# A change to a kernel

A Trainium2 kernel in raw Bass. Each change is traced through the code before it is run; then its result is given, and at the end why.

## The inputs

From the reference program:

~~~python
D_MODEL = 1024
BATCH = 1
SEQ = 512
DEPTH = 2
N_MIXERS = 2
PLE_DIM = 256
ATT_HEADS = 16
ATT_HEAD_DIM = 64
ATT_WIDTH = ATT_HEADS * ATT_HEAD_DIM
QUERY_BLOCK = 128
REC_HEADS = 8
REC_KEY_DIM = 128
REC_VAL_DIM = 128
REC_WIDTH = REC_HEADS * REC_KEY_DIM
REC_VWIDTH = REC_HEADS * REC_VAL_DIM
CHUNK = 64
N_ATT_LAYERS = (DEPTH + 1) // 2
N_REC_LAYERS = DEPTH // 2
EPS = 1e-6
DEPTH_2 = 1
HEAD_DIM = 64
N_HEADS_A = 8
N_HEADS_B = 8
WIDTH_A = N_HEADS_A * HEAD_DIM
WIDTH_B = N_HEADS_B * HEAD_DIM
ROPE_DIM = HEAD_DIM // 4
ROPE_THETA = 500000.0
IDX_HEADS = 8
IDX_DIM = 64
TOPK_MAX = 256
BLOCK_Q = 128
D_FF = 4 * D_MODEL
IN_SPLITS = (WIDTH_A, WIDTH_A, WIDTH_A,
             WIDTH_B, WIDTH_B, WIDTH_B,
             IDX_HEADS * IDX_DIM, IDX_DIM,
             IDX_HEADS,
             D_MODEL, D_MODEL)
IN_COLS = sum(IN_SPLITS)
_drawn_inputs = setup_inputs
def setup_inputs(seed=0):
    out = dict(first_inputs(seed))
    for name, value in second_inputs(seed + 1).items():
        if name != "x":
            out[name + "_2"] = value
    return out
def setup_inputs(seed=0):
    import zlib
    import numpy as np
    out = dict(_drawn_inputs(seed))
    spreads = {}
    factors = {'b_ada_2': 4.807, 'g_post_mix_2': 3.677, 'g_pre_ffn_2': 3.712, 'g_post_ffn_2': 3.82}
    for name, (base, spread) in spreads.items():
        noise = np.random.default_rng([zlib.crc32(name.encode()), seed]).standard_normal(out[name].shape)
        drawn = base * np.exp(spread * noise) if base else spread * noise
        out[name] = __import__('jax').numpy.asarray(drawn.astype(out[name].dtype))
    for name, factor in factors.items():
        out[name] = (out[name] * factor).astype(out[name].dtype)
    return out
~~~

## The kernel

This version passes the check below. Parts that the changes do not touch are left out, as marked.

~~~python
from contextlib import ExitStack
import numpy as np
import concourse.bass as bass
from concourse import mybir
P = 128
T = 512
TT = T // P
D = 1024
KT = D // P
G = 512
HD = 64
NEG = -3.0e38
EPS = 1e-6
TOPK = min(256, T // 4)
# ... lines 15 to 22 left out
F32 = mybir.dt.float32
F32R = mybir.dt.float32r
I32 = mybir.dt.int32
# ... lines 26 to 32 left out
def out_stages(l, extra):
    return [(f"outa{l}", "DDDD", 2, 0, 0), (f"pt{l}", "DD", 0, 0, 0), *extra, (f"outb{l}", "DDDD", 2, 0, 0),
            (f"mid{l}", MID, 2, 0, 0), (f"pg{l}", "A" * 8, 4, 8, 0)]
STAGES = [
    ("tv0", TV, 2, 0, 0), ("v0", "AAAA", 2, 0, 0), ("fl0", "A", 0, 0, 0), ("q0", "A" * 8, 4, 0, 0), ("ka0", "AAAA", 2, 0, 0),
    ("ada_a", "A", 0, 0, 0), ("kb0", "AAAA", 2, 0, 0), ("ada_b", "A", 0, 0, 0), ("g0", "", 4, 0, 0),
    *out_stages(0, [("modt", "A", 0, 0, 0)]),
    ("tv1", TV, 2, 0, 0), ("v1", "AAAA", 2, 0, 0), ("fq1", "A" * 16, 8, 8, 0), ("g1", "", 4, 0, 0), ("at1", "A" * 8, 0, 8, 8),
    *out_stages(1, []),
    ("tv2", TV, 2, 0, 0), ("qi2", "AAAAAAADDDAA", 2, 4, 0), ("vb2", "AAAAAAA" * 4, 2, 0, 0), ("qka2", "A" * 16, 4, 8, 0),
    ("b2", "A" * 8, 4, 0, 0), ("ga2", "", 4, 0, 0), ("gb2", "", 4, 0, 0), ("merge2", "A" * 16, 4, 16, 8),
# ... lines 44 to 52 left out
SLOTS = 3
def stk(i, e, u):
    return 6 * i + 2 * (2 - u) + e + 1
class Chain:
    def __init__(self, eng, sem):
        self.eng, self.sem, self.n = eng, sem, 0
    def mark(self, ins):
        self.n += 1
        ins.then_inc(self.sem, 1)
    def wait(self):
        self.eng.wait_ge(self.sem, self.n)
    def after(self, ins):
        self.mark(ins)
        self.wait()
def build(nc, a):
    ctx = ExitStack()
    with ctx:
        def sb(name, shape, dt=F32):
            return ctx.enter_context(nc.sbuf_tensor(name, shape, dt))
# ... lines 72 to 81 stand in the diff
        y_at = nc.sbuf_base
        yh = sb("yh", [P, KT, T], F32R)
        yl_at = nc.sbuf_base
        yl = sb("yl", [P, KT, T], F32R)
        wk = nc.alloc_sbuf_tensor_at("work_hi", [P, KT, T], F32, offset=y_at)
        wl = nc.alloc_sbuf_tensor_at("work_lo", [P, KT, T], F32, offset=yl_at)
        raw, wh, wlo = [], [], []
        for s in range(SLOTS):
            raw_at = nc.sbuf_base
            raw.append(sb(f"w_raw{s}", [P, 4, G]))
            wlo.append(nc.alloc_sbuf_tensor_at(f"w_lo{s}", [P, 4, G], F32R, offset=raw_at))
            wh.append(sb(f"w_hi{s}", [P, 4, G], F32R))
        beside_h = [x[:, :, :].rearrange("p a (b c) -> p (a b) c", b=2) for x in wh]
        beside_l = [x[:, :, :].rearrange("p a (b c) -> p (a b) c", b=2) for x in wlo]
        beside_r = [x[:, :, :].rearrange("p a (b c) -> p (a b) c", b=2) for x in raw]
        ev = sb("ev", [P, 4, T])
        grow = sb("gain_row", [P, D])
        mask = sb("causal_mask", [P, T])
        ident = sb("ident", [P, P])
        small = sb("small_columns", [P, P])
# ... lines 102 to 106 left out
        lbc = sb("lb_cols", [P, 6, KT])
        stat = sb("stat", [P, 64])
        stat2 = sb("stat2", [P, 32])
        sel_neg = sb("head_select_neg", [P, 16], F32R)
        m8 = sb("max8", [P, 8])
        one = sb("one", [P, 1])
        perm = slot["D"][:, 3072:3200]
        rope = [slot["D"][:, 2048:2560], slot["D"][:, 2560:3072]]
        dup, perm_dup = slot["D"][:, 3200:3328], slot["D"][:, 3328:3456]
        wki = slot["B"][:, 2 * D:3 * D].rearrange("p (k n) -> p k n", k=KT)
        wki_h = nc.alloc_sbuf_tensor_at("w_ki_hi", [P, KT, P], F32R, offset=at["B"] + 12288)
        wki_l = nc.alloc_sbuf_tensor_at("w_ki_lo", [P, KT, P], F32R, offset=at["B"] + 8192)
        ki_raw = feat["A"][:, 7, :]
        idx_r = [feat["B"][:, j, :] for j in range(4)]
        ada_w = [wk[:, 0:4, :], wk[:, 4:8, :], wl[:, 0:4, :]]
        ada_acc = [wl[:, j, :] for j in range(4, 8)] + [ev[:, j, :] for j in range(4)] + [feat["D"][:, j, :] for j in range(4)]
        msum = ev[:, 0, 0:48]
        tok_p = slot["C"][:, 0:1024].rearrange("p (t d) -> p t d", t=TT)
        junk = [slot["C"][:, 2048 + D * j:3072 + D * j] for j in range(2)]
        mod_rows = slot["C"][0:48, 1024:1152]
        p_h = nc.alloc_sbuf_tensor_at("p_hi", [P, 2, T], F32R, offset=at["D"])
        p_l = nc.alloc_sbuf_tensor_at("p_lo", [P, 2, T], F32R, offset=at["D"] + 4096)
        g_row, s_row = slot["B"][:, 0:D], slot["B"][:, D:2 * D]
        g_row3, s_row3 = slot["A"][:, 0:D], slot["A"][:, D:2 * D]
        wfl = slot["B"][:, 3 * D:4 * D].rearrange("p (k n) -> p k n", k=KT)
        wfl_h = nc.alloc_sbuf_tensor_at("w_fl_hi", [P, KT, P], F32R, offset=at["B"] + 4096)
        wfl_l = nc.alloc_sbuf_tensor_at("w_fl_lo", [P, KT, P], F32R, offset=at["B"] + 8192)
        tri, ones, strict, strict_neg = (grow[:, j * P:j * P + P] for j in range(4))
        stk_sp = [[feat["A"][:, 3 * e + u, :] for u in range(3)] for e in range(2)]
# ... lines 136 to 142 stand in the diff
        r_f2 = wk[:, 0:4, :].rearrange("p a (b c) -> p (a b) c", b=2)
        r_tree = wl[:, 0:4, :].rearrange("p a (b c) -> p (a b) c", b=2)
# ... lines 145 to 150 stand in the diff
        top_s = [[ev[:, e, :], ev[:, 2 + e, :], wl[:, 4 + e, :]] for e in range(2)]
        top_p = [[wk[:, 4 + 2 * j + e, :] for j in range(2)] for e in range(2)]
        nmax, esum, rsum = stat[:, 16:24], stat[:, 48:56], stat[:, 56:64]
        ps = ctx.enter_context(nc.psum_tensor("banks", [P, 8, 512], F32))
        w_landed = [sem(f"w_landed{s}") for s in range(SLOTS)]
        w_split, w_ready, w_free = sem("w_split"), sem("w_ready"), sem("w_free")
        bank_full, free = sem("bank_full"), {"A": sem("free_act"), "D": sem("free_dve")}
        ev_free, hi_done = sem("ev_free"), sem("hi_done")
        const_in, late_in = sem("const_in"), sem("late_in")
        dve_self, act_self = sem("dve_self"), sem("act_self")
        stored = sem("stored")
        S = {}
        def sg(name):
            if name not in S:
                S[name] = sem(name)
            return S[name]
        def emptied(n):
            return free[WHO[n]], WHO[:n + 1].count(WHO[n])
        def cols(w, c0, n=G, k0=0, kn=4):
            return w[k0 * P:(k0 + kn) * P, c0:c0 + n].rearrange("(k p) n -> p k n", p=P)
# ... lines 171 to 180 left out
        def _(sp):
# ... lines 182 to 191 left out
            def load_groups(w, n, c0=0):
                for g in range(n):
                    load(cols(w, c0 + g * G))
                    load(cols(w, c0 + g * G, k0=4))
            def load_beside(w, c0):
                for t in range(4):
                    s = slot_of()
                    sp.dma_start(beside_r[s], cols(w, c0 + t * 256, 256, kn=KT)).then_inc(w_landed[s], 16)
# ... lines 200 to 219 left out
            for c0 in (2 * D, 2 * D + G, D, D + G, 0, G):
                load_groups(win1, 1, c0)
# ... lines 222 to 245 left out
        def _(pool):
            for c in range(CHUNKS):
                s, kn = c % SLOTS, rows_of_chunk(c)
                pool.wait_ge(w_split, c + 1)
                for k in range(kn):
                    ins = pool.tensor_tensor(wlo[s][:, k, :], raw[s][:, k, :], wh[s][:, k, :].bitcast(F32), ALU.subtract)
                ins.then_inc(w_ready, 1)
        @block.tensor
        def _(pe):
# ... lines 255 to 259 left out
            def three(out, s, k, act_h, act_l, ak, m, feature_major, start, stop):
                cut = slice(m * P, m * P + P)
                if feature_major:
                    w_h, w_l, x_h, x_l = wh[s][:, k, cut], wlo[s][:, k, cut], act_h[:, ak, :], act_l[:, ak, :]
# ... lines 264 to 266 left out
                w_h, w_l, x_h, x_l = wh[s][:, k, :], wlo[s][:, k, :], act_h[:, ak, cut], act_l[:, ak, cut]
# ... lines 268 to 270 left out
            def group(n, c, feature_major, act_h=xh, act_l=xl, a0=0, chunks=2, kn=4, ready=None, tile_ready=None):
                for ch in range(chunks):
                    pe.wait_ge(w_ready, c + (ch + 1))
                    for m in range(4):
# ... lines 275 to 287 left out
                        elif m == 3:
                            mm.then_inc(w_free, 1)
            def group_by_halves(n, c, act_h, act_l, tile_ready=None):
                for half in range(2):
                    for ch in range(2):
                        if half == 0:
                            pe.wait_ge(w_ready, c + (ch + 1))
                        for m in (2 * half, 2 * half + 1):
# ... lines 296 to 304 left out
                        if half == 1:
                            pe.drain().then_inc(w_free, 1)
            def groups(name, count, kinds, skip=0, **kw):
                n0, c0 = BASE[name][0] + 4 * skip, BASE[name][1] + 2 * skip
                for g in range(count):
                    group(n0 + 4 * g, c0 + 2 * g, kinds, **kw)
# ... lines 311 to 350 left out
            def beside(x, tile, k):
                c = BASE[x][1] + tile // 2
                cut = slice(tile % 2 * P, tile % 2 * P + P)
                if k == 0:
                    pe.wait_ge(sg(x + "_free"), tile + 1)
                    pe.wait_ge(w_ready, c + 1)
                w_h, w_l = beside_h[c % SLOTS][:, k, cut], beside_l[c % SLOTS][:, k, cut]
                pe.matmul(ps[:, 7, :], w_h, xh[:, k, :], start=k == 0, stop=False)
                pe.matmul(ps[:, 7, :], w_h, xl[:, k, :], start=False, stop=False)
                mm = pe.matmul(ps[:, 7, :], w_l, xh[:, k, :], start=False, stop=k == 7)
                if k == 7:
                    mm.then_inc(sg(x + "_full"), 1)
                    if tile % 2:
                        pe.drain().then_inc(w_free, 1)
# ... lines 365 to 367 left out
            def attention(x, pairs, bias, side, probs, turned, q_of, k_of, v_of):
                steps, per = 4 * pairs, pairs // 2
                for t in range(steps + 3):
                    if t < steps:
# ... lines 372 to 376 left out
                        for e in range(2):
                            hs = slice(HD * e, HD * e + HD)
# ... lines 379 to 381 left out
                        if bias:
                            for e in range(2):
                                hs = slice(HD * e, HD * e + HD)
                                pe.matmul(banks[e], sel_neg[hs, 2 * i + e:2 * i + e + 1].broadcast_to([HD, P]), bias_k[hs, 0:kw],
# ... lines 386 to 406 left out
                    if t < steps:
                        for k in SPREAD[per][t % per]:
                            beside(side, t // per, k)
# ... lines 410 to 438 left out
            attention("fox", 8, True, "g0", fox_s, fox_p, lambda i: feat["A"][:, i, :], lambda i: feat["B"][:, i, :],
                      lambda j, hd: tok["C"][:, j, HD * hd:HD * hd + HD])
            def out_and_ple(l):
# ... lines 442 to 454 left out
                groups(f"outb{l}", 1, False, act_h=yh, act_l=yl)
                n0, c0, _, _ = BASE[f"mid{l}"]
                pe.wait_ge(*emptied(BASE[f"pt{l}"][0] + 1))
                for half in range(2):
                    group(n0 + 8 * half, c0 + half, False, act_h=p_h, act_l=p_l, chunks=1, kn=2)
                    for t in (2 * half, 2 * half + 1):
                        turn(n0 + MID_T[t], t, h, (sg(f"post{l}"), t + 1))
                groups(f"pg{l}", 1, False, tile_ready=lambda m: emptied(n0 + MID_T[m] + 1))
                group_by_halves(BASE[f"pg{l}"][0] + 4, BASE[f"pg{l}"][1] + 2, xh, xl)
            out_and_ple(0)
            norm_and_values("tv1", sg("tv1_xn"))
            groups("v1", 1, False)
            groups("fq1", 4, True)
# ... lines 468 to 485 stand in the diff
                            beside("g1", 2 * i + unit // 8, unit % 8)
                if i > 0:
                    pe.wait_ge(sg("rec_out"), 2 * i)
                for e in range(2):
                    pe.wait_ge(sg("kd_ready"), 2 * i + (e + 1))
                    for j in range(TT - 1):
                        mm = pe.transpose(ps[:, 3 + e, j * P:j * P + P], k_[e][:, j * P:j * P + P], ident[:, :])
                    mm.then_inc(sg("kd_turned"), 1)
                for e in range(2):
                    v0 = (2 * i + e) * P
                    pe.wait_ge(sg("kd_copied"), 2 * i + (e + 1))
                    for j in range(TT - 1):
                        cut = slice(j * P, j * P + P)
                        mm = pe.matmul(ps[:, 5 + e, cut], r_kt[e][:, cut], tok["D"][:, j, v0:v0 + P], start=True, stop=True)
# ... lines 500 to 506 stand in the diff
                        if j > 0:
                            pe.wait_ge(sg("state"), 6 * i + (3 * e + j))
                            mm = pe.matmul(ps[:, 3 + e, cut], q_[e][:, cut], r_st[e][j - 1], start=False, stop=True)
                    mm.then_inc(sg("rec_full"), 1)
            pe.wait_ge(sg("g1_free"), 9)
            transposes("at1", tok["D"], (sg("o_normed"), 1))
            out_and_ple(1)
            norm_and_values("tv2", sg("tv2_xn"))
            def permuted(n, m, matrix, src):
                pe.wait_ge(*emptied(m))
                wait_bank(n)
                pe.matmul(bank(n), matrix, src, start=True, stop=True).then_inc(bank_full, 1)
            def rope_group(n, c):
                group(n, c, True)
                for m in range(4):
                    permuted(n + 4 + m, n + m, perm, ev[:, m, :])
# ... lines 523 to 532 left out
            permuted(n + 5, n, perm, ev[:, 0, :])
            permuted(n + 6, n + 1, perm, ev[:, 1, :])
# ... lines 535 to 540 left out
            permuted(n + 10, n + 2, perm, ev[:, 2, :])
            permuted(n + 11, n + 3, perm, ev[:, 3, :])
            n, c, _, _ = BASE["vb2"]
            for m in range(TT):
# ... lines 545 to 557 left out
                for q in range(1, TT):
# ... lines 559 to 561 left out
                    for e in range(2):
                        hs = slice(HD * e, HD * e + HD)
                        pe.matmul(bank(n + 2 * q + e - 1)[:, 0:kw], feat["A"][hs, m, q * P:q * P + P], ki_raw[hs, 0:kw],
                                  start=True, stop=True).then_inc(bank_full, 1)
                n += 7
            n0, c0, u0, _ = BASE["qka2"]
            for g in range(2):
                rope_group(n0 + 8 * g, c0 + 2 * g)
            n0, c0, _, _ = BASE["b2"]
            for g in range(2):
                group(n0 + 4 * g, c0 + 2 * g, True)
# ... lines 573 to 579 left out
            for i in range(4):
                qs, ks = feat["D"][:, i, :], feat["D"][:, 4 + i, :]
                for unit in range(4):
                    beside("gb2", 2 * i, unit)
                for j in reversed(range(TT)):
                    for e in range(2):
                        hs, u = slice(HD * e, HD * e + HD), STK_UNIT[j][0]
                        if i > 0:
                            pe.wait_ge(sg("stk_att"), stk(i - 1, e, u))
                        mm = pe.matmul(unit_bank(e, j, j), ks[hs, j * P:j * P + P], qs[hs, j * P:T], start=True, stop=True)
                        if j < 3:
                            mm.then_inc(sg("stk_z"), 1)
                for unit in range(4, 11):
                    beside("gb2", 2 * i + unit // 8, unit % 8)
                for j in reversed(range(TT)):
                    for e in range(2):
                        hs = slice(HD * e, HD * e + HD)
                        pe.wait_ge(sg("stk_sp"), stk(i, e, STK_UNIT[j][0]))
                        pe.matmul(unit_bank(e, j, j), ks[hs, j * P:j * P + P], qs[hs, j * P:T], start=True, stop=False)
# ... lines 599 to 605 left out
                for unit in range(11, 16):
                    beside("gb2", 2 * i + 1, unit % 8)
                if i > 0:
                    pe.wait_ge(sg("stk_out"), i)
                for j in range(TT):
                    for e in range(2):
                        hs, v0 = slice(HD * e, HD * e + HD), G + i * P + HD * e
                        u, o = STK_UNIT[j]
                        pe.wait_ge(sg("stk_att"), stk(i, e, u))
                        mm = pe.matmul(ps[hs, 6, j * P:T], tok["C"][:, j, v0:v0 + HD], stk_at[e][u][:, o:o + (TT - j) * P],
# ... lines 616 to 619 left out
            n0, c0, _, _ = BASE["merge2"]
            for g in range(4):
                group(n0 + 4 * g, c0 + g, True, act_h=yh, act_l=yl, a0=4 * (g % 2), chunks=1)
# ... lines 623 to 627 left out
            def half_of(half, m, ch):
                cut, s, w = slice(2 * half * P, 2 * half * P + 2 * P), (c + ch) % SLOTS, slice(m * P, m * P + P)
                out = bank(n0 + 8 + m)[:, cut]
                for k in range(4):
                    pe.matmul(out, wh[s][:, k, w], xh[:, 4 * ch + k, cut], start=ch == 0 and k == 0, stop=False)
                    pe.matmul(out, wh[s][:, k, w], xl[:, 4 * ch + k, cut], start=False, stop=False)
                    mm = pe.matmul(out, wlo[s][:, k, w], xh[:, 4 * ch + k, cut], start=False, stop=ch == 1 and k == 3)
# ... lines 635 to 659 left out
        def _(act):
            A = Chain(act, act_self)
            highs = [0]
            def high(c):
# ... lines 664 to 668 left out
                act.activation(wh[s][:, 0:kn, :], raw[s][:, 0:kn, :], ACT.Copy).then_inc(w_split, 1)
            def high_after(name, d=0):
                high(BASE[name][1] + d + 2)
            def empty(n, dst, func=ACT.Copy, **kw):
                act.wait_ge(bank_full, n + 1)
                act.activation(dst, ps[:, n % 8, :], func, **kw).then_inc(free["A"], 1)
            def empty_to_ev(n, u, func=ACT.Copy, **kw):
                act.wait_ge(ev_free, u + 1)
                empty(n, ev[:, u % 4, :], func, **kw)
            squares = []
            def square(name, src, total, to=None):
# ... lines 680 to 682 left out
                to = (junk[j % 2] if to is None else to)[:, 0:src.shape[1]]
# ... lines 684 to 694 left out
            def turned(name, n, t):
                for b in range(2):
                    act.wait_ge(bank_full, n + b + 1)
                    act.activation(xh[:, 4 * b:4 * b + 4, t * P:t * P + P], ps[:, (n + b) % 8, :].rearrange("p (k c) -> p k c", k=4),
                                   ACT.Copy).then_inc(sg(name + "_hi"), 1)
# ... lines 700 to 725 left out
            def out_and_ple(l):
# ... lines 727 to 739 left out
                for k in range(2):
                    act.wait_ge(bank_full, n + k + 1)
                    act.activation(p_h[:, k, :], ps[:, (n + k) % 8, :], ACT.Copy).then_inc(sg(f"pt{l}_hi"), 1)
                if l == 0:
                    n = BASE["modt"][0]
                    act.wait_ge(bank_full, n + 1)
                    act.activation(mod_rows, ps[0:48, n % 8, 0:P], ACT.Copy).then_inc(free["A"], 1)
# ... lines 747 to 756 left out
                for half in range(2):
                    for m in range(TT):
                        empty(n0 + 8 * half + m, token_dst("A", half)(m))
                    high_after(f"mid{l}", half)
                    for t in (2 * half, 2 * half + 1):
# ... lines 762 to 774 left out
                def square_of_half(m):
                    half, t = divmod(m, 4)
                    act.wait_ge(sg(f"pg{l}_h"), m + 1)
                    c = (28 if half else 8) + t
                    square(name, h[:, t, half * G:half * G + G], stat[:, c:c + 1])
# ... lines 780 to 799 left out
            def beside(x, tile, dst):
                act.wait_ge(sg(x + "_full"), tile + 1)
                act.activation(dst, ps[:, 7, :], ACT.Copy).then_inc(sg(x + "_free"), 1)
            def attention(x, pairs, side, probs, turned, emptied):
                steps, per = 4 * pairs, pairs // 2
                for t in range(steps + 2):
# ... lines 806 to 815 left out
                    if t >= 2:
                        b = t - 2
                        kw = (b % 4 + 1) * P
                        for e in range(2):
# ... lines 820 to 822 left out
                            act.activation(turned[e][b % 2][:, 0:kw], ps[:, 4 + e, 0:kw], ACT.Copy).then_inc(sg(x + "_evac"), 1)
            def gate_of_fox(tile):
                g, th = feat["A"][:, tile, :], feat["B"][:, tile, :]
                act.wait_ge(sg("g0_full"), tile + 1)
                act.activation(g, ps[:, 7, :], ACT.Copy, scale=0.5).then_inc(sg("g0_free"), 1)
                act.wait_ge(sg("g0_free"), tile + 2)
                act.activation(th, g, ACT.Tanh).then_inc(sg("g0_tanh"), 1)
            act.dma_start(ident[:, :], a["c_ident"]).then_inc(const_in, 16)
# ... lines 831 to 833 left out
            act.dma_start(mask[:, :], a["c_mask"]).then_inc(late_in, 16)
            act.dma_start(grow[:, :], a["norm_post"][0].partition_broadcast(P)).then_inc(sg("grow0"), 16)
            act.wait_ge(const_in, 48)
            A.after(act.activation(stat[:, 40:48], c_col, ACT.Silu))
            act.sem_inc(sg("c_silu"), 1)
            act.preload_act_table_set("sqrt_and_others")
            for t in range(TT):
                act.wait_ge(sg(f"x_in{t}"), 16)
                square("tv0", h[:, t, :], stat[:, 8 + t:9 + t], to=tok["A"][:, t, :])
# ... lines 843 to 854 left out
            A.after(act.activation(feat["B"][:, 7, :], feat["B"][:, 6, :], ACT.Abs))
            A.after(act.activation(feat["B"][:, 7, :], feat["B"][:, 7, :], ACT.Exp, scale=-1.0))
            act.activation(feat["B"][:, 7, :], feat["B"][:, 7, :], ACT.Ln, bias=1.0).then_inc(sg("fl_ln"), 1)
            empty_groups("q0", 2, lambda m: feat["A"][:, m, :], scale=HD ** -0.5)
            act.wait_ge(sg("fox_bias"), 1)
            empty_groups("ka0", 1, lambda m: feat["B"][:, m, :])
            for name, c0, c1 in (("ada_a", 0, 32), ("ada_b", 32, 48)):
                n = BASE[name][0]
                act.wait_ge(bank_full, n + 1)
                act.activation(msum[:, c0:c1], ps[:, n % 8, c0:c1], ACT.Copy).then_inc(free["A"], 1)
                if c0 == 0:
                    empty_groups("kb0", 1, lambda m: feat["B"][:, 4 + m, :])
            act.sem_inc(sg("g0_free"), 1)
            attention("fox", 8, "g0", fox_s, fox_p, gate_of_fox)
            act.wait_ge(sg("lb_sub"), 1)
            act.activation(lbc[:, 3:5, :], lbc[:, 3:5, :], ACT.Exp).then_inc(sg("lb_exp"), 1)
            out_and_ple(0)
            empty_groups("v1", 1, lambda m: tok["D"][:, m, G:D])
            n0, _, u0, _ = BASE["fq1"]
            for m in range(8):
                if m % 4 == 0:
                    high_after("fq1", m // 2)
                empty_to_ev(n0 + m, u0 + m, ACT.Sigmoid)
                if m % 4 == 3:
                    high_after("fq1", m // 2)
# ... lines 880 to 889 stand in the diff
                    act.activation(r_kt[e], ps[:, 3 + e, 0:384], ACT.Copy).then_inc(sg("kd_copied"), 1)
                for e in range(2):
                    act.wait_ge(sg("rec_full"), 2 * i + (e + 3))
                    for j in range(TT):
                        act.activation(r_junk[:, (4 * e + j) % 2 * P:(4 * e + j) % 2 * P + P], ps[:, 3 + e, j * P:j * P + P],
                                       ACT.Square, accum_out=stat2[:, i * 8 + 4 * e + j:i * 8 + 4 * e + j + 1])\
                           .then_inc(sg("junk"), 1)
                        act.wait_ge(sg("junk"), 8 * i + (4 * e + j + 1))
                    act.activation(tok["D"][:, :, (2 * i + e) * P:(2 * i + e + 1) * P],
                                   ps[:, 3 + e, :].rearrange("p (t d) -> p t d", t=TT), ACT.Copy).then_inc(sg("rec_out"), 1)
            gated("at1", gate1, scale=ocol[:, 0:1])
            out_and_ple(1)
            act.dma_start(rope[0], a["c_cos"]).then_inc(sg("rope_in"), 16)
            act.dma_start(rope[1], a["c_sin"]).then_inc(sg("rope_in"), 16)
            act.dma_start(slot["D"][:, 3072:3456], a["c_perm"]).then_inc(sg("rope_in"), 16)
# ... lines 905 to 918 left out
            for m, b in enumerate((5, 6, 10, 11)):
                empty(n + b, feat["A"][:, m, :])
            n = BASE["vb2"][0]
            for m in range(TT):
# ... lines 923 to 925 left out
                for j in range(6):
# ... lines 927 to 931 left out
                    act.activation(idx_r[b % 4][:, 0:kw], ps[:, (n + 7 * m + j + 1) % 8, 0:kw], ACT.Relu).then_inc(free["A"], 1)
# ... lines 933 to 940 left out
            act.sem_inc(sg("ga2_free"), 1)
            attention("top", 4, "ga2", top_s, top_p, lambda tile: beside(
                "ga2", tile, feat["A"][:, tile, :] if tile < 2 else feat["B"][:, GATE_A[tile], :]))
            for k in range(KT):
                src = feat["A"][:, GATE_A.index(k), :] if GATE_A.index(k) < 2 else feat["B"][:, k, :]
# ... lines 946 to 993 left out
            for half in range(2):
                for m in (2 * half, 2 * half + 1):
                    square_of_bank("outb2", BASE["outb2"][0] + m, stat[:, 4 + m:5 + m])
                    root("outb2", stat[:, 12 + m:13 + m], stat[:, 4 + m:5 + m], stat[:, m:m + 1])
                if half == 0:
# ... lines 999 to 1026 left out
            for m in range(8):
                half, t = divmod(m, 4)
                act.wait_ge(*emptied(n + m))
                square("post3", tok["B"][:, t, half * G:half * G + G], stat[:, 4 * half + t:4 * half + t + 1])
# ... lines 1031 to 1037 left out
        def _(dve):
            V = Chain(dve, dve_self)
            dve.sem_inc(ev_free, 4)
# ... lines 1041 to 1052 left out
            def inverse_roots(dst, x, minus_half, y2):
                V.mark(dve.tensor_scalar(minus_half, x, -0.5, None, ALU.mult))
                V.after(dve.tensor_scalar(dst.bitcast(I32), x.bitcast(I32), -0.5, float(0x5F3759DF), ALU.mult, ALU.add))
# ... lines 1056 to 1059 left out
            def unit_rows(name, t, g, s=None):
# ... lines 1061 to 1064 left out
                dve.sem_inc(sg(name + "_xn"), 1)
# ... lines 1066 to 1075 left out
            def gain_of_second_half(l, m):
                n = BASE[f"outb{l}"][0] + m
                dve.wait_ge(sg(f"outb{l}_squared"), m + 1)
                V.mark(dve.tensor_tensor(tok["B"][:, m, G:D], ps[:, n % 8, :], grow[:, G:D], ALU.mult))
                dve.wait_ge(sg(f"outb{l}_root"), m + 1)
                V.wait()
# ... lines 1082 to 1089 left out
            def gated(name, gate):
                n0, _, u0, s0 = BASE[name]
                for m in range(8):
                    dve.wait_ge(sg(name + "_silu"), m + 1)
                    dve.wait_ge(*emptied(n0 + m))
                    e = ev[:, (u0 + m) % 4, :]
                    V.after(dve.tensor_tensor(e, e, gate(m), ALU.mult))
                    split_tile(e, s0 + m, Y, m).then_inc(ev_free, 1)
            def out_and_ple(l):
# ... lines 1099 to 1110 left out
                def add_gated(m):
                    half, t = divmod(m, 4)
                    dve.wait_ge(*emptied(n0 + m))
                    e = ev[:, (u0 + m) % 4, :]
                    hh = h[:, t, half * G:half * G + G]
                    V.after(dve.tensor_tensor(e, e, tok["A"][:, t, half * G:half * G + G], ALU.mult))
                    V.after(dve.tensor_tensor(hh, hh, e, ALU.add))
                    dve.sem_inc(ev_free, 1)
                    dve.sem_inc(sg(f"pg{l}_h"), 1)
# ... lines 1120 to 1126 left out
                if l:
# ... lines 1128 to 1130 left out
                    dve.sem_inc(sg("ki_split"), 1)
# ... lines 1132 to 1173 left out
            def gated_output_of_fox(i):
                g, w = feat["A"][:, i, :], feat["B"][:, i, :]
# ... lines 1176 to 1179 left out
                dve.sem_inc(sg("fox_out"), 1)
# ... lines 1181 to 1186 left out
            def modulation():
                dve.wait_ge(sg("c_silu"), 1)
                for n in range(12):
                    acc = ada_acc[n]
                    for c in (2 * n, 2 * n + 1):
# ... lines 1192 to 1199 left out
                        dve.sem_inc(sg("ada_used"), 1)
                    dve.sem_inc(sg("ada_acc"), 1)
# ... lines 1202 to 1210 left out
                dve.sem_inc(sg("mod_ready"), 1)
            def forget_bias():
# ... lines 1213 to 1222 left out
                dve.sem_inc(sg("fox_bias"), 1)
# ... lines 1224 to 1237 left out
            dve.sem_inc(sg("fl_split"), 1)
# ... lines 1239 to 1254 left out
            V.after(dve.tensor_scalar(lbc[:, 5, :], lbc[:, 0, :], -1.0, None, ALU.mult))
            n0, _, u0, _ = BASE["fq1"]
            for m in range(8):
                dve.wait_ge(*emptied(n0 + m))
                e = ev[:, (u0 + m) % 4, :]
                V.mark(dve.tensor_scalar(feat["B"][:, m, :], e, lbc[:, 0, m:m + 1], lbc[:, 1, m:m + 1], ALU.mult, ALU.add))
                V.after(dve.tensor_scalar(feat["C"][:, m, :], e, lbc[:, 5, m:m + 1], lbc[:, 0, m:m + 1], ALU.mult, ALU.add))
                dve.sem_inc(ev_free, 1)
                below = feat["B"][:, m, :]
                for w in (2, 4, 8, 16, 32, 64, 128):
                    pairs_ = below.rearrange("p (n c) -> p n c", c=2)
                    out = r_f2[:, m, :] if w == 2 else r_tree[:, m, TREE[w]:TREE[w] + T // w]
                    V.after(dve.tensor_tensor(out.unsqueeze(2), pairs_[:, :, 0:1], pairs_[:, :, 1:2], ALU.mult))
# ... lines 1268 to 1276 stand in the diff
                    dve.wait_ge(sg("lev_used"), 16 * i + (2 * s + e - 1))
                    if s == 1:
                        V.after(dve.tensor_tensor(q_[e], q_[e], feat["B"][:, 2 * i + e, :], ALU.mult))
                        dve.sem_inc(sg("lev_qk"), 1)
                        return
# ... lines 1282 to 1305 stand in the diff
                        u = ps[:, 5 + e, j * P:j * P + P]
                        if j == 0:
                            V.after(dve.tensor_copy(r_st[e][0], u))
                        else:
                            V.after(dve.scalar_tensor_tensor(out=r_st[e][j], in0=r_st[e][j - 1],
                                                             scalar=r_tree[:, 2 * i + e, TREE[128] + j:TREE[128] + j + 1],
                                                             in1=u, op0=ALU.mult, op1=ALU.add))
                        dve.sem_inc(sg("state"), 1)
            dve.wait_ge(sg("rec_out"), 8)
            root = wk[:, 0, 0:32]
            V.after(dve.tensor_scalar(stat2[:, 0:32], stat2[:, 0:32], 1.0 / P, EPS, ALU.mult, ALU.add))
            inverse_roots(root, stat2[:, 0:32], wk[:, 0, 32:64], wk[:, 0, 64:96])
            o4 = slot["D"][:, :].rearrange("p (t h d) -> p t h d", t=TT, h=8)
            r4 = root.rearrange("p (h t) -> p t h", t=TT)
            for t in range(TT):
                V.after(dve.tensor_tensor(o4[:, t], o4[:, t], r4[:, t, :].unsqueeze(2).broadcast_to([P, 8, P]), ALU.mult))
            dve.sem_inc(sg("o_normed"), 1)
            gated("at1", gate1)
            out_and_ple(1)
            dve.wait_ge(sg("rope_in"), 48)
            def rope_tile(n, u, dst):
                dve.wait_ge(*emptied(n))
                e = ev[:, u % 4, :]
                V.mark(dve.tensor_tensor(dst, dst, rope[1], ALU.mult))
                V.mark(dve.tensor_tensor(e, e, rope[0], ALU.mult))
                V.wait()
                V.after(dve.tensor_tensor(dst, dst, e, ALU.add))
                dve.sem_inc(ev_free, 1)
            n, _, u, _ = BASE["qi2"]
            ki_sin, turned = feat["A"][:, 4, :], ps[:, (n + 9) % 8, :].rearrange("p (t c) -> p t c", t=TT)
            dve.wait_ge(bank_full, n + 10)
            V.mark(dve.tensor_tensor(ki_raw, ps[:, (n + 7) % 8, :], rope[0], ALU.mult))
            V.mark(dve.tensor_tensor(ki_sin, ps[:, (n + 8) % 8, :], rope[1], ALU.mult))
            V.after(dve.tensor_scalar(stat2[:, 0:32].rearrange("p (t h) -> p t h", t=TT), turned[:, :, 64:72], ISCALE, None, ALU.mult))
            dve.sem_inc(free["D"], 3)
            V.after(dve.tensor_tensor(ki_raw, ki_raw, ki_sin, ALU.add))
            dve.sem_inc(sg("ki_ready"), 1)
            def index_sums(m):
                for j in range(6):
# ... lines 1345 to 1352 left out
                    dve.sem_inc(sg("idx_acc"), 1)
            for m, b in enumerate((5, 6, 10, 11)):
                rope_tile(n + b, u + m, feat["A"][:, m, :])
# ... lines 1356 to 1358 left out
            tw, eq = slot["A"][:, 0:512], slot["A"][:, 512:1024]
# ... lines 1360 to 1387 left out
            dve.sem_inc(sg("gb2_free"), 1)
            def diagonals(x, u):
                return x.rearrange("p (a c) -> p a c", a=2)[:, :, 0:P] if u == 2 else x[:, 0:P].unsqueeze(1)
            def each(mask_, u):
                return mask_.unsqueeze(1).broadcast_to([P, 2 if u == 2 else 1, P])
            for i in range(4):
                dve.wait_ge(sg("gb2_full"), 2 * i + 1)
                dve.tensor_copy(ev[:, 0, :] if i == 0 else feat["D"][:, i - 1, :], ps[:, 7, :]).then_inc(sg("gb2_free"), 1)
                units = [(e, u) for u in (2, 1, 0) for e in range(2)]
                for e, u in units:
# ... lines 1398 to 1402 left out
                    dve.sem_inc(sg("stk_sp"), 1)
# ... lines 1404 to 1407 left out
                if i == 3:
                    for j in range(2):
                        dve.tensor_copy(feat["D"][:, 3 + 4 * j, :], ev[:, j, :]).then_inc(sg("gb2_moved"), 1)
                dve.wait_ge(sg("gb2_full"), 2 * i + 2)
                dve.tensor_copy(ev[:, 1, :] if i == 0 else feat["D"][:, i + 3, :], ps[:, 7, :]).then_inc(sg("gb2_free"), 1)
# ... lines 1413 to 1417 left out
            for g in range(4):
                for m in range(4):
# ... lines 1420 to 1422 left out
                    e, ya = ev[:, (u0 + 4 * g + m) % 4, :], feat["B"][:, GATE_A[k], :]
# ... lines 1424 to 1430 left out
                    dve.sem_inc(ev_free, 1)
# ... lines 1432 to 1448 left out
            def squared_relu(n, u, s, i):
                for m in range(4):
                    dve.wait_ge(*emptied(n + m))
                    e = ev[:, (u + m) % 4, :]
# ... lines 1453 to 1474 left out
                V.after(dve.tensor_tensor(tok["D"][:, t, 0:G], tok["B"][:, t, 0:G], grow[:, 0:G], ALU.mult))
            for t in range(TT):
                m = 4 + t
                y = tok["B"][:, t, G:D]
                dve.wait_ge(bank_full, n + m + 1)
                dve.tensor_tensor(y, y, ps[:, (n + m) % 8, :], ALU.add).then_inc(free["D"], 1)
                dve.wait_ge(*emptied(n + m))
                V.mark(dve.tensor_tensor(tok["D"][:, t, G:D], y, grow[:, G:D], ALU.mult))
                dve.wait_ge(sg("post3_root"), t + 1)
                V.after(dve.reciprocal(stat[:, 12 + t:13 + t], stat[:, 12 + t:13 + t]))
                dve.scalar_tensor_tensor(out=h[:, t, :], in0=tok["D"][:, t, :], scalar=stat[:, 12 + t:13 + t], in1=h[:, t, :],
                                         op0=ALU.mult, op1=ALU.add).then_inc(sg("final"), 1)
def constants():
# ... lines 1488 to 1499 stand in the diff
    freq = np.float32(500000.0) ** (-np.arange(0, 16, 2, dtype=np.float32) / np.float32(16))
    ang = pos[:, None] * freq[None, :].astype(np.float32)
    cos, sin = np.cos(ang).astype(np.float32), np.sin(ang).astype(np.float32)
    fcos, fsin, perm = np.ones((P, T), np.float32), np.zeros((P, T), np.float32), np.zeros((P, 3, P), np.float32)
    for base in (0, 64):
        for f in range(8):
            fcos[base + f] = fcos[base + 8 + f] = cos[:, f]
            fsin[base + f], fsin[base + 8 + f] = -sin[:, f], sin[:, f]
            perm[base + 8 + f, 0, base + f] = perm[base + f, 0, base + 8 + f] = 1.0
# ... lines 1509 to 1515 stand in the diff
    return np.asarray(v, np.float32).reshape(-1, P).T
def packed(x):
    sel, b_f, w_f = np.zeros((P, 16), np.float32), np.zeros(P, np.float32), np.zeros((D, P), np.float32)
    for r in range(0, P, 32):
        sel[r:r + 16] = np.eye(16, dtype=np.float32)
        b_f[r:r + 16] = x["att_b_f"][0]
        w_f[:, r:r + 16] = x["att_w_in"][0][:, 4 * D:4 * D + 16]
    parts = [x["b_ada_2"][0], x["c_2"][0], x["g_pre_mix_2"][0], x["g_post_mix_2"][0], x["g_pre_ffn_2"][0], x["g_post_ffn_2"][0],
             x["rec_lb"], x["rec_out_norm"][0], b_f]
    small = np.concatenate([columns(v) for v in parts] + [sel, np.full((P, 6), EPS, np.float32)], axis=1)
    w_f = w_f.reshape(KT, P, P).transpose(1, 0, 2).reshape(P, KT * P)
    w_ki = np.zeros((D, P), np.float32)
    w_ki[:, 0:72] = x["w_in_2"][0][:, 7 * G:7 * G + 72]
    w_ki = w_ki.reshape(KT, P, P).transpose(1, 0, 2).reshape(P, KT * P)
    return {"c_small": np.ascontiguousarray(small), "c_w_fl": np.ascontiguousarray(w_f), "c_w_ki": np.ascontiguousarray(w_ki)}
INPUTS = ["x", "p", "norm_pre", "norm_post", "att_w_in", "att_w_out", "rec_w_in", "rec_w_out", "ple_w_proj", "ple_w_gate",
          "w_ada_2", "w_in_2", "w_up_a_2", "w_up_b_2", "w_out_2", "w_ff1_2", "w_ff2_2"]
def kernel(**inputs):
# ... lines 1534 to 1536 left out
    arrays = {name: np.ascontiguousarray(inputs[name]) for name in INPUTS}
    arrays.update(constants())
    arrays.update(packed({name: np.asarray(x) for name, x in inputs.items()}))
    aps = {name: nc.dram_tensor(name + "_dram", x.shape, mybir.dt.from_np(x.dtype), kind="ExternalInput").ap()
           for name, x in arrays.items()}
    aps["out"] = nc.dram_tensor("out_dram", (1, T, D), F32, kind="ExternalOutput").ap()
# ... lines 1543 to 1545 left out
~~~

## The check

Each version is built for the chip and then run in the instruction-level simulator with its race detector on. The run must end, and the outputs must be finite and agree with the reference within bounds. A version can fail by a data race, a semaphore race, a deadlock, NaN or inf, wrong values, a read of memory that it has not written, or a refusal by the build. The simulator fills memory that was never written with NaN and refuses most reads of bytes that still belong to an earlier tile.

## Change 1, to the kernel above

~~~diff
--- before.py
+++ after.py
@@ -72,10 +72,10 @@
         def sem(name):
             return ctx.enter_context(nc.semaphore(name))
         h = sb("h", [P, TT, D])
-        slot, at = {}, {}
-        for x in "ABCD":
-            at[x] = nc.sbuf_base
-            slot[x] = sb(f"slot_{x}", [P, 4096])
+        slots_at = nc.sbuf_base
+        slots = sb("slots", [P, 4 * 4096])
+        at = {x: slots_at + 4 * 4096 * j for j, x in enumerate("ABCD")}
+        slot = {x: slots[:, 4096 * j:4096 * j + 4096] for j, x in enumerate("ABCD")}
         feat = {x: slot[x][:, :].rearrange("p (k t) -> p k t", k=KT) for x in "ABCD"}
         tok = {x: slot[x][:, :].rearrange("p (t d) -> p t d", t=TT) for x in "ABCD"}
         xh, xl = sb("xh", [P, KT, T], F32R), sb("xl", [P, KT, T], F32R)
@@ -136,7 +136,7 @@
         stk_at = [[feat["A"][:, 6, :], feat["A"][:, 7, :], slot["C"][:, 0:G]],
                   [slot["C"][:, j * D:j * D + G] for j in (1, 2, 3)]]
         isc = slot["A"][:, 2048:3328]
-        level = ev[:, 0:2, :].rearrange("p a (l s) -> p (a l) s", l=4).bitcast(I32)
+        level = ev[:, 0, 0:192].rearrange("p (l s) -> p l s", l=6).bitcast(I32)
         r_sc = [wk[:, 4 + e, :] for e in range(2)]
         def gate1(tile):
             return wk[:, 6 + tile, :] if tile < 2 else feat["A"][:, tile - 2, :]
@@ -145,6 +145,7 @@
         r_kt = [wl[:, 4 + e, 0:384] for e in range(2)]
         r_st = [[wl[:, 4 + e, 384:512]] + [wl[:, 6, (2 * e + j) * P:(2 * e + j + 1) * P] for j in range(2)] for e in range(2)]
         r_junk = wl[:, 7, 0:2 * P]
+        r_near = [wl[:, 7, (2 + e) * P:(3 + e) * P] for e in range(2)]
         bias_k = nc.alloc_sbuf_tensor_at("bias_k", [P, T], F32R, offset=at["D"] + 2048 * 4)
         fox_s = [[ev[:, e, :], ev[:, 2 + e, :], feat["D"][:, 5 + e, :]] for e in range(2)]
         fox_p = [[feat["D"][:, 2 * j + e, :] for j in range(2)] for e in range(2)]
@@ -468,18 +469,23 @@
             all_banks_free("at1")
             pe.sem_inc(sg("rec_full"), 2)
             pe.wait_ge(sg("f_ready"), KT)
-            pe.wait_ge(sg("lev_kept"), 2)
+            pe.wait_ge(sg("r_cleared"), 1)
             for i in range(4):
                 q_, k_ = [feat["A"][:, 2 * i + e, :] for e in range(2)], [feat["C"][:, 2 * i + e, :] for e in range(2)]
                 for s in range(8):
                     for e in range(2):
                         if s > 0:
                             pe.wait_ge(sg("lev_qk"), 14 * i + (2 * s + e - 1))
-                        if s > 0 or i > 0:
-                            pe.wait_ge(sg("lev_kept"), 16 * i + (2 * s + e + 1))
+                        if 0 < s < 7:
+                            pe.wait_ge(sg("lev_kept"), 12 * i + (2 * s + e - 1))
+                        elif s == 7 or i > 0:
+                            pe.wait_ge(sg("far_kept"), 4 * i + (e + 1 if s == 7 else e - 1))
+                        w = max(32, 1 << s - 1) if s else 32
                         for j in range(TT):
-                            cut = slice(j * P, j * P + P)
-                            mm = pe.matmul(ps[:, e, cut], k_[e][:, cut], q_[e][:, cut], start=True, stop=True)
+                            for b in range(0, P, w if s < 6 else 2 * w):
+                                ks, qs = j * P + b, j * P + b + (w if s > 5 else 0)
+                                mm = pe.matmul(ps[b:b + w, e, j * w:j * w + w], k_[e][:, ks:ks + w], q_[e][:, qs:qs + w],
+                                               start=True, stop=True)
                         mm.then_inc(sg("lev_used"), 1)
                         u = 2 * s + e
                         for unit in [u] if u < 8 else [] if u == 8 else [u - 1] if u < 15 else [14, 15]:
@@ -500,7 +506,8 @@
                     mm.then_inc(sg("state_add"), 1)
                 for e in range(2):
                     v0 = (2 * i + e) * P
-                    pe.wait_ge(sg("lev_kept"), 16 * i + (e + 17))
+                    pe.wait_ge(sg("near_out"), 2 * i + (e + 1))
+                    pe.wait_ge(sg("far_kept"), 4 * i + (e + 3))
                     for j in range(TT):
                         cut = slice(j * P, j * P + P)
                         mm = pe.matmul(ps[:, 3 + e, cut], r_sc[e][:, cut], tok["D"][:, j, v0:v0 + P], start=True, stop=j == 0)
@@ -880,10 +887,27 @@
             empty_groups("fq1", 2, lambda m: feat["A"][:, m, :], skip=8)
             act.sem_inc(sg("g1_free"), 1)
             act.wait_ge(sg("f_ready"), KT)
-            act.dma_start(ev[:, 0:2, :], a["c_levels"].rearrange("p (a s) -> p a s", a=2)).then_inc(sg("level_in"), 16)
+            act.dma_start(ev[:, 0, 0:192], a["c_levels"]).then_inc(sg("level_in"), 16)
+            def chunked(x, rows, c0, w):
+                return x[rows, :].rearrange("p (j c) -> p j c", j=TT)[:, :, c0:c0 + w]
+            def far(i, e, s):
+                w = 1 << s - 1
+                act.wait_ge(sg("lev_used"), 16 * i + (2 * s + e + 1))
+                for b in range(0, P, 2 * w):
+                    ins = act.activation(chunked(r_sc[e], slice(b, b + w), b + w, w), chunked(ps[:, e, 0:TT * w], slice(b, b + w), 0, w), ACT.Copy)
+                ins.then_inc(sg("far_kept"), 1)
+            act.wait_ge(sg("r_cleared"), 1)
             for i in range(4):
-                for m in range(2):
-                    beside("g1", 2 * i + m, gate1(2 * i + m))
+                beside("g1", 2 * i, gate1(2 * i))
+                for e in range(2):
+                    act.wait_ge(sg("lev_kept"), 12 * i + (e + 11))
+                    for b in range(0, P, 32):
+                        ins = act.activation(chunked(r_sc[e], slice(b, b + 32), b, 32), chunked(r_near[e], slice(b, b + 32), 0, 32), ACT.Copy)
+                    ins.then_inc(sg("near_out"), 1)
+                for s in (6, 7):
+                    for e in range(2):
+                        far(i, e, s)
+                beside("g1", 2 * i + 1, gate1(2 * i + 1))
                 high_after("g1", i)
                 for e in range(2):
                     act.wait_ge(sg("kd_turned"), 2 * i + (e + 1))
@@ -1268,9 +1292,10 @@
                     below = out
                 dve.sem_inc(sg("f_ready"), 1)
             dve.wait_ge(sg("level_in"), 16)
-            V.mark(dve.memset(r_sc[0], 0.0))
-            V.after(dve.memset(r_sc[1], 0.0))
-            dve.sem_inc(sg("lev_kept"), 2)
+            for x in (*r_sc, *r_near):
+                V.mark(dve.memset(x, 0.0))
+            V.wait()
+            dve.sem_inc(sg("r_cleared"), 1)
             for i in range(4):
                 q_, k_ = [feat["A"][:, 2 * i + e, :] for e in range(2)], [feat["C"][:, 2 * i + e, :] for e in range(2)]
                 def decay(e, s):
@@ -1282,24 +1307,24 @@
                     half = 1 << (s - 2)
                     f = (feat["B"][:, 2 * i + e, :] if half == 1 else r_f2[:, 2 * i + e, :] if half == 2 else
                          r_tree[:, 2 * i + e, TREE[half]:TREE[half] + T // half])
-                    f = f.rearrange("p (n c) -> p n c", c=2)
-                    q, k = (x[e].rearrange("p (n c) -> p n c", c=2 * half) for x in (q_, k_))
-                    lo, hi, shape = slice(0, half), slice(half, 2 * half), [P, T // (2 * half), half]
-                    V.mark(dve.tensor_tensor(q[:, :, hi], q[:, :, hi], f[:, :, 0:1].broadcast_to(shape), ALU.mult))
-                    V.after(dve.tensor_tensor(k[:, :, lo], k[:, :, lo], f[:, :, 1:2].broadcast_to(shape), ALU.mult))
+                    n = T // (2 * half)
+                    x = bass.AP(slots[:, :].tensor, (2 * i + e) * T + half, [[4 * 4096, P], [2 * 4096 - half, 2], [2 * half, n], [1, half]])
+                    f = bass.AP(f.tensor, f.offset, [f.ap[0], [1, 2], [2, n], [0, half]])
+                    V.after(dve.tensor_tensor(x, x, f, ALU.mult))
                     dve.sem_inc(sg("lev_qk" if s < 8 else "kd_ready"), 1)
                 def keep(e, s):
                     dve.wait_ge(sg("lev_used"), 16 * i + (2 * s + e + 1))
-                    if s == 0:
-                        dve.wait_ge(sg("rec_full"), 2 * i + (e + 1))
-                    V.after(dve.copy_predicated(r_sc[e].rearrange("p (n c) -> p n c", c=P),
-                                                level[:, s:s + 1, :].broadcast_to([P, TT, P]),
-                                                ps[:, e, :].rearrange("p (n c) -> p n c", c=P)))
+                    if s == 0 and i > 0:
+                        dve.wait_ge(sg("near_out"), 2 * (i - 1) + (e + 1))
+                    V.after(dve.copy_predicated(r_near[e].rearrange("p (n c) -> p n c", c=32),
+                                                level[:, s:s + 1, :].broadcast_to([P, TT, 32]),
+                                                ps[:, e, 0:P].rearrange("p (n c) -> p n c", c=32)))
                     dve.sem_inc(sg("lev_kept"), 1)
                 for s in range(1, 9):
                     for e in range(2):
                         decay(e, s)
-                        keep(e, s - 1)
+                        if s < 7:
+                            keep(e, s - 1)
                 for e in range(2):
                     dve.wait_ge(sg("state_add"), 2 * i + (e + 1))
                     for j in range(TT - 1):
@@ -1488,12 +1513,13 @@
     i = np.arange(P)
     causal = np.zeros((P, T), np.float32)
     causal[:, 384:] = np.where(i[None, :] > i[:, None], NEG, 0.0)
-    s, t = i[:, None], i[None, :]
-    levels = np.zeros((P, 8, P), np.float32)
-    for l in range(1, 8):
+    s, t = i[:, None] % 32, i[None, :32]
+    levels = np.zeros((P, 6, 32), np.float32)
+    for l in range(1, 6):
         half = 1 << (l - 1)
         levels[:, l] = (s // (2 * half) == t // (2 * half)) & (s % (2 * half) < half) & (t % (2 * half) >= half)
     levels[:, 0] = s == t
+    s, t = i[:, None], i[None, :]
     stick = np.concatenate([-(s >= t).astype(np.float32), -np.ones((P, P), np.float32), (s < t).astype(np.float32),
                             np.where(s < t, 0.0, NEG).astype(np.float32)], axis=1)
     pos = np.arange(T, dtype=np.float32)
@@ -1509,7 +1535,7 @@
             perm[8 + f, 2, base + f] = perm[f, 2, base + 8 + f] = 1.0
         perm[:HD, 1, base:base + HD] = np.eye(HD, dtype=np.float32)
     return {
-        "c_ident": np.eye(P, dtype=np.float32), "c_mask": causal, "c_levels": levels.reshape(P, 8 * P),
+        "c_ident": np.eye(P, dtype=np.float32), "c_mask": causal, "c_levels": levels.reshape(P, 192),
         "c_stick": stick, "c_cos": fcos, "c_sin": fsin, "c_perm": perm.reshape(P, 3 * P),
     }
 def columns(v):
~~~

### Trace

1. The diff, in order.
- Slots: four tensors become one `slots` [P, 16384]. `at[x]` and `slot[x]` are derived from it.
- `level` shrinks to `ev[:, 0, 0:192]`. `r_near` is new in `wl[:, 7, 256:512]`.
- PE: the start wait becomes `r_cleared`. Level matmuls are cut to 32- or 64-row blocks in banks 0 and 1. Waits use `lev_kept` (12 per i) and `far_kept` (4 per i). The output product waits `near_out` and `far_kept`.
- ACT: smaller level DMA, new copies into `r_sc`, and `beside` of the odd tile moved after them.
- DVE: four memsets, a merged decay through hand-built APs, and `keep` for levels 0 to 5 only, into `r_near`.
- Constants: levels become [P, 6, 32].

2. Slot addresses. 4096 fp32 is 16384 bytes, so `slots_at + 4 * 4096 * j` gives offsets 0, 16384, 32768, 49152, which equal the element slices at 4096j. `wki_h` at B + 12288 still lands on B's elements from 3072. `slot[x]` is now a view, and the printed uses slice or rearrange its contiguous free dimension, which a view allows. The total SBUF size does not grow.

3. Block shapes. At s = 0..5, w = 32 and b = 0, 32, 64, 96. The output is `ps[b:b+32, e, 32j:32j+32]`, with keys and queries both at jP + b. At s = 6, w = 32 and b = 0, 64, with queries at jP + b + 32. At s = 7, w = 64 and b = 0, with queries at jP + 64 and output columns to 256. Levels up to 5 have half at most 16, so they stay in 32-wide diagonal blocks. Level 6 pairs rows b..b+31 with columns b+32..b+63, and level 7 pairs rows 0..63 with columns 64..127. These match the old masks.

4. Is an output at partition 96 legal? The Trainium skill's TensorE page allows column positions 0/32/64/96 for an output. Contraction stays at 128 rows and M is 32 or 64. Each matmul is its own group with `start=True`, so a later one in the same bank only clears bits and no partial sum is lost. All columns read in step 6 are written.

5. Bank handoffs. `keep(e, s-1)` is increment number 12i + 2(s-1) + e + 1 = 12i + 2s + e - 1, exactly PE's value for s = 1..6. For i = 0, s = 1, e = 0 that is 1; for i = 3, s = 6, e = 1 it is 48, the total. At s = 7 PE waits 4i + e + 1, which is `far(i, e, 6)`. At s = 0, i = 1, e = 0 it waits 3, which is `far(0, 0, 7)`; i = 3, e = 1 waits 12, the last of i = 2. `far` reads only after `lev_used` 16i + 2s + e + 1. DVE's last read of bank e precedes PE's s = 6 write, so DVE and ACT do not meet in the bank.

6. Evacuation views. `chunked(ps[:, e, 0:TT*w], ...)` splits 128 or 256 columns into four chunks of w. Source and destination have the same rows. `r_sc` chunks are 128 wide with columns b + w, so the far block falls right. `r_near` is four chunks of 32 and goes to columns b of each `r_sc` chunk. Cells below the diagonal keep the memset zero in both buffers. Masks for levels 0 to 5 cover every s <= t cell in each block, so each i overwrites all its live cells.

7. Could ACT write `r_sc` before its zeros, or while PE still reads it? `act.wait_ge(sg("r_cleared"), 1)` follows DVE's four marked memsets and `V.wait()`. At the end of trip i ACT waits `rec_full` 2i + e + 3; with the initial 2 this means both products of trip i finished. Thus trip i + 1 cannot overwrite live scores. PE's read waits `near_out` 2i + e + 1 and `far_kept` 4i + e + 3, the level-7 copy of the same e. Near, level-6 and level-7 regions are disjoint.

8. `r_near` handoff. ACT waits `lev_kept` 12i + e + 11, which is keep(e, 5) after its `V.after`. DVE at s = 0, i > 0 waits `near_out` 2(i - 1) + e + 1, the previous copy. `wl[:, 7, 256:512]` is outside `r_junk` (0:256), `r_st` (row 6) and `r_tree` (rows 0:4). The `at1` splits reuse it only after `rec_out` 8, behind ACT's reads.

9. The removed `rec_full` wait in `keep` may also have guarded `r_st`. DVE writes `r_st` after `state_add` 2i + e + 1. PE posts that on a matmul issued after trip i - 1's output products, and the TensorE page says matmuls complete in program order. So the old readers have finished, and the suspicion closes.

10. The merged decay. The base is (2i + e)512 + half in A. The second block adds 8192 - half, giving C at (2i + e)512. With half = 1, i = 0, e = 0: A elements 1, 3, ... and C elements 0, 2, .... With half = 64, n = 4: A 64..127 of each 128 and C 0..63. At i = 3, e = 1 the base is 3584 + half, within A and C. The factor AP reads element 0 of each pair for q and 1 for k, as the two old multiplies did. Its partition entry comes from `f.ap[0]`, and later steps stay in the partition's row: 16384 elements for `slots`, with the step below the 16-bit limit. Three free dimensions fit the three 3-D patterns of the tensor-tensor layout. Input and output coincide element for element. The one `V.after` closes both writes before `lev_qk` or `kd_ready`.

11. Deadlock from the moved `beside`? Tile 2i gets its unit 7 at u = 7, before level 6. ACT evacuates it, then awaits keep 5. DVE needs only `lev_used` for that, and PE reaches those matmuls since `g1_free` for tile 2i + 1 (wanted at u = 9) is already given. PE at s = 7 needs far level 6, which ACT does next. Far level 7 for e = 1 needs the matmul just before units 14 and 15; PE then fills tile 2i + 1. `high_after` for chunk i + 2 comes later, but tiles of trip i use chunk i. No circle forms. Gate tile 2i + 1 goes to A[2i - 1], whose query was last read before the `rec_full` waits.

12. Constants. `i % 32` rows against 32 columns give [P, 32] per level; 6 × 32 = 192 matches the DMA and reshape. s and t are restored before `stick`. The `ev` write follows `f_ready` = KT, after DVE consumed the old sigmoid tiles.

13. The riskiest new access is ACT's write of `r_sc` while PE may still read the previous trip. The `rec_full` waits at 2i + e + 3 close it. The hand-built decay AP is next, and its index arithmetic agrees. Nothing traced leads to a failure, so a pass is expected; the remaining doubt is the build's view of the four-dimensional AP and the partition-96 outputs.

Verdict before the run: it passes the check (chance of passing: 85 in 100).

### Result

The version passed the check. It also gave the right result on a Trainium2 chip.

## Why change 1 passed

A near version read memory that it had not written, or went out of bounds:

~~~text
RuntimeError: Attempt to read data for sbuf tensor slots_abcd_60 (id: 43) accessed memory that's potentially conflicting with
  - slot_A (line 71, 
~~~

From that version to this one:

~~~diff
--- before.py
+++ after.py
@@ -73,8 +73,8 @@
             return ctx.enter_context(nc.semaphore(name))
         h = sb("h", [P, TT, D])
-        slot, at = {}, {}
-        for x in "ABCD":
-            at[x] = nc.sbuf_base
-            slot[x] = sb(f"slot_{x}", [P, 4096])
+        slots_at = nc.sbuf_base
+        slots = sb("slots", [P, 4 * 4096])
+        at = {x: slots_at + 4 * 4096 * j for j, x in enumerate("ABCD")}
+        slot = {x: slots[:, 4096 * j:4096 * j + 4096] for j, x in enumerate("ABCD")}
         feat = {x: slot[x][:, :].rearrange("p (k t) -> p k t", k=KT) for x in "ABCD"}
         tok = {x: slot[x][:, :].rearrange("p (t d) -> p t d", t=TT) for x in "ABCD"}
@@ -147,5 +147,4 @@
         r_junk = wl[:, 7, 0:2 * P]
         r_near = [wl[:, 7, (2 + e) * P:(3 + e) * P] for e in range(2)]
-        slots = nc.alloc_sbuf_tensor_at("slots_abcd", [P, 4 * 4096], F32, offset=at["A"])
         bias_k = nc.alloc_sbuf_tensor_at("bias_k", [P, T], F32R, offset=at["D"] + 2048 * 4)
         fox_s = [[ev[:, e, :], ev[:, 2 + e, :], feat["D"][:, 5 + e, :]] for e in range(2)]
~~~

The easiest place to break was the merged decay. It reads and writes q in slot A and k in slot C through one hand-built pattern on `slots[:, :].tensor`. The offset `(2 * i + e) * T + half` and the step `2 * 4096 - half` land on the same elements as the old two multiplies. Correct addresses are not enough: the simulator also asks under which tensor those bytes were written.

In the near version `slot_A` and its fellows were separate tensors, and `slots` was a second tensor laid over them with `alloc_sbuf_tensor_at("slots_abcd", ...)`. The queries had been written through `feat["A"]`, so under `slot_A`. The read through `slots_abcd` was refused, as the message states by naming both. That the reader was the decay is likely, as it is the only printed use of `slots` beyond its views.

Here `slots = sb("slots", [P, 4 * 4096])` is the owner, and `slot[x]` is a slice of it. Writer and decay therefore share one tensor. The rule comes from the message and the check's text. The new handoffs hold too: `near_out`, `far_kept`, `lev_kept` and ACT's `rec_full` waits order each buffer's reuse.

The trace in hindsight. The forecast was right. Step 2 saw the single tensor, and step 10 recounted the decay's addresses, but neither asked under which name the decayed bytes were written, which is what the near version failed on. Steps 5, 7 and 8 close the handoffs, and their counts recompute (48, 3, 12).

Step 8, "`r_st` (row 6)": `r_st[e][0]` is `wl[:, 4 + e, 384:512]`, so rows 4 and 5 as well; row 7 is still clear. Step 11, "Gate tile 2i + 1 goes to A[2i - 1]": for i = 0 it is `wk[:, 7, :]`; the index holds from i = 1.

The pass settles step 13's doubts about the decay pattern and the partition-96 outputs. The chip result was right as well.

To carry over. When a change reaches several existing buffers through one hand-built access pattern, check that the pattern's tensor is the one under which those bytes were written, as well as that its offsets and steps land on the right elements.
